# A change to a kernel

A Trainium2 kernel in Tile. Each change is traced through the code before it is run; then its result is given, and at the end why.

## The inputs

From the reference program:

~~~python
D_MODEL = 1024
BATCH = 1
SEQ = 512
DEPTH = 1
DEC_BATCH = 1
DEC_SEQ = 64
PAST_LEN = 512
CHUNK = 64
D_A = D_MODEL
D_B = D_MODEL
CONV_A_WIDTH = 3
CONV_B_WIDTH = 31
D_FF = 2816
D_IN = 3 * D_A + 2 * D_B + 2 * D_MODEL
EPS = 1e-6
kernel_name = "hybrid_streaming_conv_encoder_step"
_drawn_inputs = setup_inputs
def setup_inputs(seed: int = 0) -> dict:
    key = jax.random.key(seed)
    k = jax.random.split(key, 24)
    f32 = jnp.float32
    def nrm(kk, shape, scale):
        return jax.random.normal(kk, shape, f32) * scale
    def gain(kk, shape):
        return 1.0 + 0.02 * jax.random.normal(kk, shape, f32)
    L = DEPTH
    return {
        "x_prompt": nrm(k[0], (BATCH, SEQ, D_MODEL), 1.0),
        "x_sample": nrm(k[1], (DEC_BATCH, DEC_SEQ, D_MODEL), 1.0),
        "cache_conv_a": nrm(k[2], (L, DEC_BATCH, CONV_A_WIDTH - 1, D_A), 1.0),
        "cache_conv_b": nrm(k[3], (L, DEC_BATCH, CONV_B_WIDTH - 1, D_B), 1.0),
        "ffn1_norm": gain(k[4], (L, D_MODEL)),
        "ffn1_w_gate_up": nrm(k[5], (L, D_MODEL, 2 * D_FF), D_MODEL ** -0.5),
        "ffn1_w_down": nrm(k[6], (L, D_FF, D_MODEL), D_FF ** -0.5),
        "mix_norm": gain(k[7], (L, D_MODEL)),
        "w_in": nrm(k[8], (L, D_MODEL, D_IN), D_MODEL ** -0.5),
        "conv_a_w": nrm(k[9], (L, CONV_A_WIDTH, D_A), CONV_A_WIDTH ** -0.5),
        "conv_b_w": nrm(k[10], (L, CONV_B_WIDTH, D_B), CONV_B_WIDTH ** -0.5),
        "conv_b_bias": nrm(k[11], (L, D_B), 0.02),
        "conv_b_ln_g": gain(k[12], (L, D_B)),
        "conv_b_ln_b": nrm(k[13], (L, D_B), 0.02),
        "w_a_out": nrm(k[14], (L, D_A, D_MODEL), D_A ** -0.5),
        "w_b_out": nrm(k[15], (L, D_B, D_MODEL), D_B ** -0.5),
        "w_out": nrm(k[16], (L, D_MODEL, D_MODEL), D_MODEL ** -0.5),
        "ffn2_norm": gain(k[17], (L, D_MODEL)),
        "ffn2_w_gate_up": nrm(k[18], (L, D_MODEL, 2 * D_FF), D_MODEL ** -0.5),
        "ffn2_w_down": nrm(k[19], (L, D_FF, D_MODEL), D_FF ** -0.5),
        "final_norm": gain(k[20], (D_MODEL,)),
    }
def setup_inputs(seed=0):
    import zlib
    import numpy as np
    out = dict(_drawn_inputs(seed))
    spreads = {}
    factors = {'ffn1_norm': 4.79,
     'conv_b_bias': 5.01,
     'conv_b_ln_g': 46.387,
     'conv_b_ln_b': 45.075,
     'ffn2_norm': 8.0,
     'final_norm': 8.704,
     'cache_conv_a': 5.662}
    for name, (base, spread) in spreads.items():
        noise = np.random.default_rng([zlib.crc32(name.encode()), seed]).standard_normal(out[name].shape)
        drawn = base * np.exp(spread * noise) if base else spread * noise
        out[name] = __import__('jax').numpy.asarray(drawn.astype(out[name].dtype))
    for name, factor in factors.items():
        out[name] = (out[name] * factor).astype(out[name].dtype)
    return out
~~~

## The kernel

This version passes the check below.

~~~python
from contextlib import ExitStack
import concourse.bass as bass
import concourse.tile as tile
from concourse import mybir
from concourse._compat import with_exitstack
F32 = mybir.dt.float32
F32R = mybir.dt.float32r
I32 = mybir.dt.int32
AF = mybir.ActivationFunctionType
ALU = mybir.AluOpType
P = 128
D = 1024
KT = D // P
DFF = 2816
FT = DFF // P
SEQ = 512
DSEQ = 64
KU = KT // 2
T = SEQ + DSEQ
H = T // 2
EPS = 1e-6
WA, WB = 3, 31
HA, HB = WA - 1, WB - 1
LA = HA + SEQ + HA + DSEQ
LB = HB + SEQ + HB + DSEQ
R_N1, R_NM, R_N2, R_NF = 0, 1, 2, 3
R_CA = 4
R_CB = R_CA + WA
R_BIAS = R_CB + WB
R_LG, R_LB = R_BIAS + 1, R_BIAS + 2
R_HA = R_LB + 1
R_HB = R_HA + HA
NPAR = R_HB + HB
NHIST = 2 * HB + 2 * HA
GROUPS = (range(0, 5), range(5, 10), range(10, 16), range(16, FT))
LATE = range(3, KT)
HALVES = ((0, H), (H, T))
LATE_SPANS = (((0, 304),), ((304, T),))
FIRST_KS = (1, 3, 4)
WARM = 10
PLAIN = {"f1": 3, "f2": 1}
IN_TURN = (0, 4, 1, 5, 2, 6, 3, 7)
SIX = ((0, 0), (1, 0), (0, 1), (1, 1), (2, 0), (2, 1))
RAWS = 6
NS_COL, NS_LOAD = 1 / 2.4, 32 / 2.4
NS_EL, NS_OP = 1 / 0.96, 70
RAW_J = 3
AHEAD = 1500
class Ordered:
    def __init__(self, tc, engine, cost=None):
        self.tc, self.engine, self.cost, self.time = tc, engine, cost, 0.0
    def __getattr__(self, op):
        fn = getattr(self.engine, op)
        def call(*args, **kwargs):
            if self.cost is not None:
                self.time += self.cost(op, args[0], args[-1])
            return self.tc.keep_in_program_order(fn(*args, **kwargs))
        return call
def columns(ap):
    n = 1
    for size in ap.shape[1:]:
        n *= size
    return n
def dve_cost(op, out, _):
    n = columns(out)
    if op == "tensor_scalar":
        return n * NS_EL / 2 + 2 * NS_OP
    return n * NS_EL + NS_OP * (2 if op == "scalar_tensor_tensor" else 1)
def pe_cost(op, _, moving):
    return columns(moving) * NS_COL + NS_LOAD
@with_exitstack
def tile_encoder_step(
    ctx: ExitStack,
    tc: tile.TileContext,
    x, params, ffn1_gu, ffn1_dn, w_in, w_a_out, w_b_out, w_out, ffn2_gu, ffn2_dn,
    y, hist,
):
    nc = tc.nc
    pe, dve, sca, pool = (
        Ordered(tc, e, c)
        for e, c in (
            (nc.tensor, pe_cost), (nc.vector, dve_cost), (nc.scalar, None), (nc.gpsimd, None)
        )
    )
    cpool = ctx.enter_context(tc.tile_pool(name="cpool", bufs=1))
    wraw = ctx.enter_context(tc.tile_pool(name="wraw", bufs=RAWS))
    wsp = ctx.enter_context(tc.tile_pool(name="wsp", bufs=8))
    act = ctx.enter_context(tc.tile_pool(name="act", bufs=44))
    conv = ctx.enter_context(tc.tile_pool(name="conv", bufs=KT))
    tmp = ctx.enter_context(tc.tile_pool(name="tmp", bufs=6))
    rpool = ctx.enter_context(tc.tile_pool(name="rpool", bufs=1))
    mmps = ctx.enter_context(tc.tile_pool(name="mmps", bufs=4, space=bass.MemoryType.PSUM))
    uid = [0]
    def nm(s):
        uid[0] += 1
        return f"{s}_{uid[0]}"
    def atile(dt=F32, n=T):
        return act.tile([P, T], dt, tag="act", name=nm("act"))[:, :n]
    def gtile(dt=F32, n=LB):
        return conv.tile([P, 640], dt, tag="g", name=nm("g"))[:, :n]
    def utile(dt=F32, n=KU * P):
        return wsp.tile([P, KU * P], dt, tag="u", name=nm("u"))[:, :n]
    def wtile(dt=F32, n=LB - HB):
        return conv.tile([P, LB - HB], dt, tag="w", name=nm("w"), bufs=6)[:, :n]
    def ttile(dt=F32):
        return tmp.tile([P, T], dt, tag="tmp", name=nm("tmp"))
    def psum2():
        return mmps.tile([P, 2, 512], F32, tag="mm", name=nm("mm"))
    spare = []
    def bank():
        if not spare:
            t = psum2()
            spare.extend((t[:, 0, :], t[:, 1, :]))
        return spare.pop(0)
    def halves(ap):
        return ap.rearrange("p (s n) -> p s n", s=2)
    def half(ap, s):
        return ap[:, s * H : (s + 1) * H]
    ones = cpool.tile([P, P], F32, tag="ones", name="ones")
    pool.memset(ones, 1.0)
    ones_r = cpool.tile([P, P], F32R, tag="ones_r", name="ones_r")
    eps = cpool.tile([P, 1], F32, tag="eps", name="eps")
    pool.memset(eps, EPS)
    prm_src = params.rearrange("p (r j) -> p r j", j=KT)
    gains = cpool.tile([P, R_CA, KT], F32, tag="gains", name="gains")
    sca.dma_start(gains, prm_src[:, :R_CA, :])
    prm = cpool.tile([P, NPAR - R_CA, KT], F32, tag="prm", name="prm")
    hst = cpool.tile([P, KT, NHIST], F32, tag="hst", name="hst")
    X = [cpool.tile([P, T], F32, tag=f"x{j}", name=f"x{j}") for j in range(KT)]
    def table(func):
        t = cpool.tile([P, 1], F32, tag="table", name=nm("table"))
        sca.activation(t, eps, func)
    sca.copy(ones_r, ones)
    warm = psum2()
    for _ in range(WARM):
        pe.matmul(warm[:, 0, :P], ones, ones, start=True, stop=True)
    def par(j, r, n=1):
        return gains[:, r : r + n, j] if r < R_CA else prm[:, r - R_CA : r - R_CA + n, j]
    class Stream:
        def __init__(self, ahead):
            self.raws, self.last, self.loaded = [], [], []
            self.units, self.ready, self.ahead = [], {}, ahead
            self.added, self.begun, self.done = 0, 0, 0
            self.sums, self.eager = {}, False
        def raw(self, w, row0, k, col0):
            ap = w[0, row0 : row0 + k * P, col0 : col0 + P].rearrange("(k p) n -> p k n", p=P)
            self.raws.append((ap, k))
            self.last.append({})
            return len(self.raws) - 1
        def unit(self, src, k, home, low, sums=()):
            n = len(self.units)
            for s in (o for _, ops in sums for o in ops):
                if isinstance(s, int):
                    self.last[s]["added"] = n
            if isinstance(src, int):
                self.last[src]["begun" if low == "dma" else "done"] = n
            self.units.append((src, k, home, low, sums))
            return n
        def load(self, r):
            while len(self.loaded) <= r:
                ap, k = self.raws[len(self.loaded)]
                t = wraw.tile([P, KU, P], F32, tag="raw", name=nm("raw"))[:, :k, :]
                nc.sync.dma_start(t, ap)
                self.loaded.append(t)
        def load_ahead(self):
            while self.eager and len(self.loaded) < len(self.raws):
                r = len(self.loaded)
                if r >= RAWS and any(
                    n >= getattr(self, stage) for stage, n in self.last[r - RAWS].items()
                ):
                    break
                self.load(r)
        def source(self, s):
            if not isinstance(s, int):
                return self.sums[s]
            self.load(s)
            return self.loaded[s]
        def add(self):
            _, k, _, _, sums = self.units[self.added]
            for name, ops in sums:
                v = wtile(n=k * P).rearrange("p (k n) -> p k n", n=P)
                a, b = (self.source(o) for o in ops)
                dve.tensor_tensor(v, a, b, op=ALU.add)
                self.sums[name] = v
            self.added += 1
            self.load_ahead()
        def begin(self):
            n = self.begun
            src, k, home, how, _ = self.units[n]
            v = self.source(src)
            make = {"u": utile, "g": gtile, "act": atile}[home]
            hi, lo = (make(F32R, k * P).rearrange("p (k n) -> p k n", n=P) for _ in range(2))
            sca.copy(hi, v)
            if how == "dma":
                sca.mul(lo, hi.bitcast(F32), -1.0)
                pool.dma_start(lo.bitcast(F32), v, accum_op=ALU.add)
            self.ready[n] = (hi, lo)
            self.begun += 1
            self.load_ahead()
        def end(self, low=dve):
            n = self.done
            src, _, _, how, _ = self.units[n]
            if how != "dma":
                hi, lo = self.ready[n]
                low.tensor_tensor(lo, self.source(src), hi.bitcast(F32), op=ALU.subtract)
            self.done += 1
            self.load_ahead()
        def prep(self, low=dve):
            self.add()
            self.begin()
            self.end(low)
        def lead(self, n):
            self.load_ahead()
            n, total = n + self.ahead, len(self.units)
            while self.done < min(total, self.begun, n):
                self.end()
            while self.added < min(total, n + 2):
                self.add()
            while self.begun < min(total, n + 1):
                self.begin()
        def get(self, n):
            self.lead(n)
            while self.done <= n:
                self.end()
            return self.ready.pop(n)
    ws = Stream(6)
    plan = {}
    homes = [0]
    def home(other):
        homes[0] += 1
        return ("u", other)[homes[0] % 2]
    def plan_tile(name, w, row0, ks, col0, other, home_of=None):
        plan[name] = []
        for k in ks:
            r = ws.raw(w, row0, k, col0)
            plan[name].append(ws.unit(r, k, home_of or home(other), "dma"))
            row0 += k * P
    FIRST = [("f1", "g", 0), ("f1", "u", 0), ("f1", "g", 1)]
    def gu_col(part, i):
        return i * P + (DFF if part == "u" else 0)
    def plan_pair(f, gu, i):
        a21, a22, a11, a12 = (
            ws.raw(gu, h * KU * P, KU, gu_col(part, i)) for part in "ug" for h in range(2)
        )
        s1, s2, s3, s4 = (f"{f}{i}s{n}" for n in range(1, 5))
        plan[f, "s", i] = [
            ws.unit(src, KU, home("g"), low, sums)
            for src, low, sums in (
                (a11, "dma", ((s1, (a21, a22)),)),
                (s2, "dve", ((s2, (s1, a11)),)),
                (s1, "dve", ()),
                (s3, "dve", ((s3, (a11, a21)),)),
                (a12, "dma", ()),
                (s4, "dve", ((s4, (s2, a12)),)),
                (a22, "dma", ()),
            )
        ]
    def plan_ffn(f, gu, dn):
        for g, grp in enumerate(GROUPS):
            for i in grp:
                if i >= PLAIN[f]:
                    plan_pair(f, gu, i)
                    continue
                for part in "gu":
                    if (f, part, i) not in plan:
                        plan_tile((f, part, i), gu, 0, (KU, KU), gu_col(part, i), "g")
            n = len(grp)
            for j in range(KT):
                late = f == "f2" and grp[-1] == FT - 1 and j in LATE
                plan_tile(
                    (f, "d", g, j), dn, grp[0] * P, (n - n // 2, n // 2), j * P, "g",
                    "act" if late else None,
                )
    for name in FIRST:
        plan[name] = []
    row = 0
    for k in FIRST_KS:
        for name in FIRST:
            r = ws.raw(ffn1_gu, row, k, gu_col(*name[1:]))
            plan[name].append(ws.unit(r, k, "act", "dve"))
        row += k * P
    plan_ffn("f1", ffn1_gu, ffn1_dn)
    def plan_mixer(name, w, col):
        plan_tile(name, w, 0, (KU, KU), col, "act")
    for j in range(KT):
        for b in (4, 3):
            plan_mixer(("p", b, j), w_in, b * D + j * P)
    for j in range(KT):
        for b in (1, 2, 0):
            plan_mixer(("p", b, j), w_in, b * D + j * P)
    for j in range(KT):
        plan_mixer(("p", 5, j), w_in, 5 * D + j * P)
        plan_mixer(("ya", j), w_a_out, j * P)
    for j in range(KT):
        plan_mixer(("p", 6, j), w_in, 6 * D + j * P)
    for j in range(KT):
        plan_mixer(("yb", j), w_b_out, j * P)
    for j in IN_TURN:
        plan_mixer(("o", j), w_out, j * P)
    plan_ffn("f2", ffn2_gu, ffn2_dn)
    def mm(ps, w, kk, xs, first, last, spans=HALVES):
        (whi, wlo), (xh, xl) = w, xs
        parts = ((whi, xh), (whi, xl), (wlo, xh))
        for n, s in SIX:
            if s < len(spans):
                (a, b), (i, e) = parts[n], spans[s]
                pe.matmul(
                    ps[:, s, : e - i], a[:, kk, :], b[:, i:e],
                    start=first and n == 0, stop=last and n == 2,
                )
    def chunks(name):
        got = []
        for n in plan[name]:
            w = ws.get(n)
            got += [(w, kk) for kk in range(ws.units[n][1])]
        return got
    work = []
    behind = []
    def fill():
        while work and dve.time < pe.time - AHEAD:
            work.pop(0)()
    def take():
        while behind:
            ready, then = behind.pop(0)
            dve.time = max(dve.time, ready)
            then()
    early = {}
    def product(name, xs, then=None, order=None, got=None):
        if name in early:
            return early.pop(name)[:, :, :H]
        ps = psum2()
        if order or got:
            got = got or chunks(name)
            for n, k in enumerate(order or range(len(xs))):
                mm(ps, *got[k], xs[k], n == 0, n == len(xs) - 1)
        else:
            k = 0
            for n in plan[name]:
                w = ws.get(n)
                for kk in range(ws.units[n][1]):
                    mm(ps, w, kk, xs[k], k == 0, k == len(xs) - 1)
                    k += 1
        take()
        if then is None:
            dve.time = max(dve.time, pe.time)
            return ps[:, :, :H]
        fill()
        behind.append((pe.time, lambda: then(ps[:, :, :H])))
    def both(names, xs):
        ps = [psum2() for _ in names]
        ws_ = [chunks(name) for name in names]
        for k in range(len(xs)):
            for p, w in zip(ps, ws_):
                mm(p, *w[k], xs[k], k == 0, k == len(xs) - 1)
        return [p[:, :, :H] for p in ps]
    def high(v):
        hi = atile(F32R)
        sca.copy(hi, v)
        return hi
    def low(v, hi):
        lo = atile(F32R)
        dve.tensor_tensor(lo, v, hi.bitcast(F32), op=ALU.subtract)
        return lo
    def low_by_dma(v, hi):
        lo = atile(F32R)
        sca.mul(lo, hi.bitcast(F32), -1.0)
        pool.dma_start(lo.bitcast(F32), v, accum_op=ALU.add)
        return lo
    def split(v):
        hi = high(v)
        return hi, low(v, hi)
    def split_scaled(v, g):
        hi, lo = atile(F32R), atile(F32R)
        sca.activation(hi, v, AF.Copy, scale=g)
        dve.scalar_tensor_tensor(lo, v, g, hi.bitcast(F32), op0=ALU.mult, op1=ALU.subtract)
        return hi, lo
    class Sum:
        def __init__(self):
            self.acc = rpool.tile([P, T], F32, tag="acc", name=nm("acc"), bufs=2)
            self.n, self.last, self.pending, self.terms = 0, None, [], None
        def square(self, v, by=sca, span=slice(0, T)):
            self.n += 1
            out = (self.acc if self.n == 1 else ttile())[:, span]
            if by is sca:
                by.activation(out, v[:, span], AF.Square)
            else:
                by.tensor_tensor(out, v[:, span], v[:, span], op=ALU.mult)
            if self.n == KT:
                self.last = out
            elif self.n > 1:
                self.pending.append((out, span))
        def add(self, e):
            if self.pending:
                v, span = self.pending.pop(0)
                e.tensor_tensor(self.acc[:, span], self.acc[:, span], v, op=ALU.add)
        def plain(self, v):
            self.n += 1
            if self.n == 1:
                dve.tensor_copy(self.acc, v)
            elif self.n < KT:
                dve.tensor_tensor(self.acc, self.acc, v, op=ALU.add)
            else:
                self.last = v
        def gather(self, span=slice(0, T)):
            acc, hi, lo = (v[:, span] for v in (self.acc, ttile(F32R), ttile(F32R)))
            dve.tensor_tensor(acc, acc, self.last, op=ALU.add)
            sca.copy(hi, acc)
            dve.tensor_tensor(lo, acc, hi.bitcast(F32), op=ALU.subtract)
            self.terms = [(ones_r, hi), (ones_r, lo)]
        def total(self, spans=HALVES):
            p = psum2()
            span = slice(spans[0][0], spans[-1][1])
            terms = self.terms or [(ones, self.acc[:, span]), (ones, self.last)]
            for s, (i, e) in enumerate(spans):
                for n, (one, v) in enumerate(terms):
                    pe.matmul(
                        p[:, s, : e - i], one, v[:, i - span.start : e - span.start],
                        start=n == 0, stop=n == 1,
                    )
            n = spans[0][1] - spans[0][0]
            return p[:, :, :n] if len(spans) == 2 else p[:, 0, :n]
    def rstd(total, spans=HALVES):
        a, t = ttile(), ttile()
        r = rpool.tile([P, T], F32, tag="r", name=nm("r"), bufs=2)
        tot = total.total(spans)
        span = slice(spans[0][0], spans[-1][1])
        shaped = halves if len(spans) == 2 else (lambda v: v)
        a, t, y = a[:, span], t[:, span], r[:, span]
        dve.tensor_scalar(shaped(a), tot, 1.0 / D, EPS, op0=ALU.mult, op1=ALU.add)
        sca.activation(y, a, AF.Abs_reciprocal_sqrt)
        dve.scalar_tensor_tensor(t, y, -0.5, y, op0=ALU.mult, op1=ALU.mult)
        dve.tensor_tensor(t, t, a, op=ALU.mult)
        dve.scalar_tensor_tensor(y, t, 1.5, y, op0=ALU.add, op1=ALU.mult)
        return r
    class Forms:
        def __init__(self, r_g):
            self.r_g, self.b, self.t, self.parts = r_g, {}, {}, {}
        def scale(self, p):
            self.b[p] = [wtile(n=T) for _ in range(2)]
            for b, j in zip(self.b[p], (p, p + KU)):
                sca.activation(b, X[j], AF.Copy, scale=par(j, self.r_g))
        def combine(self, p):
            (b1, b2), (c, d) = self.b.pop(p), (ttile() for _ in range(2))
            for out, a, b, op in (
                (half(c, 0), half(b1, 0), half(b1, 1), ALU.subtract),
                (half(c, 1), half(b2, 1), half(c, 0), ALU.add),
                (half(d, 0), half(b1, 1), half(b2, 1), ALU.subtract),
                (half(d, 1), half(b2, 0), half(c, 1), ALU.subtract),
            ):
                dve.tensor_tensor(out, a, b, op=op)
            self.t[p] = [(v, high(v)) for v in (c, d)]
        def split(self, p, by_dma=False):
            self.parts[p] = [
                (hi, (low_by_dma if by_dma else low)(v, hi)) for v, hi in self.t.pop(p)
            ]
        def operands(self, xg):
            first, second = (
                [(half(hi, s), half(lo, s)) for hi, lo in xg] for s in range(2)
            )
            t1, t2, t3, t4 = (
                [(half(hi, s), half(lo, s)) for hi, lo in (self.parts[p][i] for p in range(KU))]
                for i in range(2) for s in range(2)
            )
            return first[:KU], t2, t1, t3, first[KU:], second[KU:], t4
    ss = Sum()
    xg = []
    def load(j):
        nc.sync.dma_start(X[j], x[j * P : (j + 1) * P, :])
    def begin(j):
        xg.append(split_scaled(X[j], par(j, R_N1)))
    def weights(lo=dve):
        for _ in FIRST:
            ws.prep(lo)
    def squares(*js):
        for j in js:
            ss.square(X[j], pool if j in (0, 2, 4) else sca)
    load(0)
    begin(0)
    squares(0)
    weights()
    load(1)
    begin(1)
    weights()
    load(2)
    load(3)
    begin(2)
    begin(3)
    squares(1, 2)
    weights(pool)
    for j in range(4, KT):
        load(j)
    ss.add(dve)
    ss.add(dve)
    squares(3)
    begin(4)
    begin(5)
    ss.add(dve)
    squares(5, 4)
    ss.add(dve)
    ss.add(dve)
    begin(6)
    begin(7)
    squares(6, 7)
    ss.add(dve)
    ws.eager = True
    for _ in range(4):
        ws.prep()
    forms1 = Forms(R_N1)
    forms1.scale(0)
    forms1.scale(1)
    forms1.combine(0)
    nc.sync.dma_start(prm, prm_src[:, R_CA:, :])
    table(AF.Abs_reciprocal_sqrt)
    first = {name: psum2() for name in FIRST}
    firstw = {}
    for name in FIRST:
        firstw[name] = []
        for n in plan[name]:
            w = ws.ready.pop(n)
            firstw[name] += [(w, kk) for kk in range(ws.units[n][1])]
    for k in range(KT):
        if k == KT - 1:
            R1 = rstd(ss)
        for name in FIRST:
            w, kk = firstw[name][k]
            mm(first[name], w, kk, xg[k], k == 0, k == KT - 1)
    early.update(first)
    name = ("f1", "u", 1)
    ps = product(name, xg)
    early[name] = ps
    def split_early(p):
        one.split(p, by_dma=True)
    def update(j, ps, R=None):
        x = halves(X[j])
        if R is None:
            dve.scalar_tensor_tensor(x, ps, 0.5, x, op0=ALU.mult, op1=ALU.add)
        else:
            t = halves(ttile())
            dve.scalar_tensor_tensor(t, ps, 0.5, halves(R), op0=ALU.mult, op1=ALU.mult)
            dve.tensor_tensor(x, x, t, op=ALU.add)
    def ffn(f, xg, sums, finish, forms, R=None, todo=()):
        todo = list(todo)
        rest = []
        def plain(i, hs):
            nonlocal R
            t, up = ttile(), (f, "u", i)
            ps = product((f, "g", i), xg, order=IN_TURN if f == "f2" and i == 0 else None)
            got = None if up in early else chunks(up)
            if R is None:
                R = rstd(sums)
            ups = product(up, xg, got=got)
            hs.append(None)
            at = len(hs) - 1
            def gate():
                dve.tensor_tensor(halves(t), ps, halves(R), op=ALU.mult)
                sca.activation(t, t, AF.Silu)
            def hidden():
                dve.tensor_tensor(halves(t), ups, halves(t), op=ALU.mult)
                hs[at] = high(t)
            def parts():
                hs[at] = hs[at], low(t, hs[at])
            if f == "f2":
                rest.extend((gate, hidden, parts))
                return
            gate()
            forming()
            hidden()
            parts()
            forming()
            if i < 2:
                for n in plan[f, "gu"[i], 2]:
                    ws.lead(n)
        def forming():
            if todo:
                for step, p in todo.pop(0):
                    step(p)
        def pair(i, hs, last):
            qu, uu, t, cu = (ttile() for _ in range(4))
            q1, u2, u3, u4 = half(qu, 0), half(qu, 1), half(uu, 0), half(uu, 1)
            q = []
            def q7():
                dve.tensor_tensor(u3, q[3], u2, op=ALU.add)
                dve.tensor_tensor(half(cu, 1), u3, q[2], op=ALU.subtract)
            def gate():
                dve.tensor_tensor(half(t, 1), q[5], u4, op=ALU.add)
                dve.tensor_tensor(t, t, R, op=ALU.mult)
                sca.activation(t, t, AF.Silu)
            steps = (
                lambda: sca.copy(q1, q[0]),
                lambda: dve.tensor_tensor(u2, q[1], q1, op=ALU.subtract),
                lambda: dve.tensor_tensor(u4, q[2], u2, op=ALU.subtract),
                q7,
                lambda: dve.tensor_tensor(half(t, 0), q[4], q1, op=ALU.add),
                gate,
            )
            for n, xs in enumerate(bs):
                w = ws.get(plan[f, "s", i][n])
                q.append(bank()[:, :H])
                for k in range(KU):
                    (whi, wlo), (xh, xl) = w, xs[k]
                    for m, (l, r) in enumerate(((whi, xh), (whi, xl), (wlo, xh))):
                        pe.matmul(
                            q[n], l[:, k, :], r, start=k == m == 0, stop=k == KU - 1 and m == 2
                        )
                if n > 0:
                    steps[n - 1]()
                if rest:
                    rest.pop(0)()
            hs.append(None)
            at = len(hs) - 1
            def up():
                if last:
                    dve.tensor_tensor(t, t, R, op=ALU.mult)
                dve.tensor_tensor(half(cu, 0), q[6], u3, op=ALU.add)
            def hidden():
                dve.tensor_tensor(cu, cu, t, op=ALU.mult)
                hs[at] = high(cu)
            def parts():
                hs[at] = hs[at], low(cu, hs[at])
            rest.extend((up, hidden, parts))
        for g, grp in enumerate(GROUPS):
            hs = []
            for i in grp:
                if i < PLAIN[f]:
                    plain(i, hs)
                    continue
                if i == PLAIN[f]:
                    bs = forms.operands(xg)
                pair(i, hs, grp[-1] == FT - 1)
            while rest:
                rest.pop(0)()
            spare.clear()
            if grp[-1] < FT - 1:
                for j, ps in enumerate(both([(f, "d", g, j) for j in range(2)], hs)):
                    update(j, ps, R)
                for j in range(2, KT):
                    update(j, product((f, "d", g, j), hs), R)
            else:
                finish(g, hs)
    def finish1(g, hs):
        table(AF.Abs_reciprocal_sqrt)
        ps = both([("f1", "d", g, j) for j in range(2)], hs)
        for j in range(KT):
            update(j, ps[j] if j < 2 else product(("f1", "d", g, j), hs))
            nxg.append(split_scaled(X[j], par(j, R_NM)))
            nss.square(X[j])
            nss.add(dve)
    nss, nxg = Sum(), []
    one = forms1
    ffn(
        "f1", xg, ss, finish1, one, R1,
        (
            ((split_early, 0), (one.scale, 2), (one.combine, 1)),
            ((split_early, 1), (one.scale, 3), (one.combine, 2)),
            ((one.split, 2), (one.combine, 3)),
            ((one.split, 3),),
        ),
    )
    ss, xg = nss, nxg
    ss.gather()
    def gate(ps, t, dst, h):
        for d0, s, n0, n in ((h, 0, 0, H), (h + H, 1, 0, SEQ - H), (2 * h + SEQ, 1, SEQ - H, DSEQ)):
            dve.tensor_tensor(
                dst[:, d0 : d0 + n], ps[:, s, n0 : n0 + n], t[:, s * H + n0 : s * H + n0 + n],
                op=ALU.mult,
            )
    def history(dst, h, j, r_h):
        pool.memset(dst[:, :h], 0.0)
        pool.tensor_copy(dst[:, h + SEQ : 2 * h + SEQ], par(j, r_h, h))
    def keep_history(src, h, length, j, col):
        pool.tensor_copy(hst[:, j, col : col + h], src[:, SEQ : SEQ + h])
        pool.tensor_copy(hst[:, j, col + h : col + 2 * h], src[:, length - h : length])
    STRETCHES = lambda h: ((0, 0, SEQ), (SEQ, h + SEQ, DSEQ))
    lnsum = Sum()
    C = []
    def taps_of(j, G):
        N = LB - HB
        w = []
        def first():
            w.extend(wtile(n=N) for _ in range(2))
            sca.activation(
                w[0], G[:, :N], AF.Identity, scale=par(j, R_CB), bias=par(j, R_BIAS)
            )
            sca.activation(w[1], G[:, 1 : 1 + N], AF.Copy, scale=par(j, R_CB + 1))
        def tap(k):
            v = w[k % 2]
            dve.scalar_tensor_tensor(
                v, G[:, k : k + N], par(j, R_CB + k), v, op0=ALU.mult, op1=ALU.add
            )
        def total():
            c = G[:, :T]
            for o, i, n in STRETCHES(HB):
                dve.tensor_tensor(
                    c[:, o : o + n], w[0][:, i : i + n], w[1][:, i : i + n], op=ALU.add
                )
            C.append(c)
        work.insert(max(0, len(work) - 6), first)
        work.extend((lambda k=k: tap(k)) for k in range(2, WB))
        work.append(total)
        work.append(lambda: lnsum.plain(C[j]))
    def scaled(js, R):
        ts = [ttile() for _ in js]
        his = []
        for j, t in zip(js, ts):
            dve.scalar_tensor_tensor(t, X[j], par(j, R_NM), R, op0=ALU.mult, op1=ALU.mult)
            his.append(high(t))
        return [(hi, low(t, hi)) for hi, t in zip(his, ts)]
    R = None
    xn = []
    gates = {}
    def gate_b(j, raw):
        def then(ps):
            t = gates[j] = ttile()
            if raw:
                dve.tensor_tensor(halves(t), ps, halves(R), op=ALU.mult)
                sca.activation(t, t, AF.Sigmoid)
                dve.tensor_tensor(t, t, R, op=ALU.mult)
            else:
                sca.activation(halves(t), ps, AF.Sigmoid)
        return then
    def value_b(j):
        G = gtile()
        history(G, HB, j, R_HB)
        def then(ps):
            gate(ps, gates.pop(j), G, HB)
            keep_history(G, HB, LB, j, 0)
            taps_of(j, G)
        return then
    for j in range(KT):
        raw = j < RAW_J
        xs = xg if raw else xn
        product(("p", 4, j), xs, gate_b(j, raw))
        if R is None:
            R = rstd(ss)
        if raw:
            xn.extend(scaled(range(3 * j, min(KT, 3 * j + 3)), R))
        product(("p", 3, j), xs, value_b(j))
    xg = xn
    AB = []
    def c_of(j):
        def then(ps):
            t = gates[j] = ttile()
            sca.copy(halves(t), ps)
        return then
    def cv_of(j):
        G = wtile(n=LA)
        history(G, HA, j, R_HA)
        def then(ps):
            gate(ps, gates.pop(j), G, HA)
            keep_history(G, HA, LA, j, 2 * HB)
            N = LA - HA
            w = gates[j] = wtile(n=N)
            sca.activation(w, G[:, 0:N], AF.Copy, scale=par(j, R_CA))
            for k in range(1, WA):
                dve.scalar_tensor_tensor(
                    w, G[:, k : k + N], par(j, R_CA + k), w, op0=ALU.mult, op1=ALU.add
                )
        return then
    def b_of(j):
        def then(ps):
            w, a = gates.pop(j), ttile()
            for d0, s, n0, n, i in (
                (0, 0, 0, H, 0), (H, 1, 0, SEQ - H, H), (SEQ, 1, SEQ - H, DSEQ, HA + SEQ)
            ):
                dve.tensor_tensor(
                    a[:, d0 : d0 + n], ps[:, s, n0 : n0 + n], w[:, i : i + n], op=ALU.mult
                )
            AB.append(split(a))
        return then
    for j in range(KT):
        for b, of in ((1, c_of), (2, cv_of), (0, b_of)):
            product(("p", b, j), xg, of(j))
    M, SGB, BA = [], [], []
    def center(j, mu):
        dve.tensor_tensor(C[j], C[j], mu, op=ALU.subtract)
        var.square(C[j])
        var.add(dve)
    def swish(i, RL, sig={}):
        if i < KT:
            dve.tensor_tensor(C[i], C[i], RL, op=ALU.mult)
            sig[i] = ttile()
            sca.activation(sig[i], C[i], AF.Sigmoid, scale=par(i, R_LG), bias=par(i, R_LB))
        j = i - 1
        if 0 <= j < KT:
            dve.tensor_scalar(
                C[j], C[j], par(j, R_LG), par(j, R_LB), op0=ALU.mult, op1=ALU.add
            )
            dve.tensor_tensor(sig[j], sig[j], C[j], op=ALU.mult)
            BA.append(high(sig[j]))
        j = i - 2
        if 0 <= j < KT:
            BA[j] = (BA[j], low(sig[j], BA[j]))
    def ga_of(j):
        def then(ps):
            t = gates[j] = ttile()
            sca.activation(halves(t), ps, AF.Sigmoid)
        return then
    def ya_of(j):
        def then(ps):
            m = atile() if j < 4 else wtile(n=T)
            dve.tensor_tensor(halves(m), ps, halves(gates.pop(j)), op=ALU.mult)
            M.append(m)
        return then
    stage, held = [0], [0]
    def advance():
        nonlocal var, mu, RL
        if stage[0] == 0 and len(C) == KT and not work:
            lnsum.gather()
        elif stage[0] == 1:
            mu = ttile()
            sca.mul(halves(mu), lnsum.total(), 1.0 / D)
            var = Sum()
            work.extend((lambda i=i: center(i, mu)) for i in range(KT))
        elif stage[0] == 2 and not work:
            var.gather()
        elif stage[0] == 3 and not held[0]:
            held[0] = 1
            return
        elif stage[0] == 3:
            RL = rstd(var)
        else:
            return
        stage[0] += 1
    var = mu = RL = None
    for j in range(KT):
        if j == 5:
            while len(C) < KT:
                work.pop(0)()
        product(("p", 5, j), xg, ga_of(j))
        advance()
        product(("ya", j), AB, ya_of(j))
        advance()
    take()
    sca.dma_start(hist.rearrange("(j p) n -> p j n", p=P), hst)
    while stage[0] < 4:
        while work:
            work.pop(0)()
        advance()
    work.extend((lambda i=i: swish(i, RL)) for i in range(KT + 2))
    def gb_of(j):
        def then(ps):
            while work and j >= 2 and len(BA) < j - 1:
                work.pop(0)()
            sg = wtile(n=T) if j < 2 else gtile(n=T)
            sca.activation(halves(sg), ps, AF.Sigmoid)
            SGB.append(sg)
        return then
    for j in range(KT):
        product(("p", 6, j), xg, gb_of(j))
    while work:
        work.pop(0)()
    take()
    MS = []
    for j in range(KT):
        ps = product(("yb", j), BA)
        dve.tensor_tensor(halves(SGB[j]), ps, halves(SGB[j]), op=ALU.mult)
        dve.tensor_tensor(M[j], M[j], SGB[j], op=ALU.add)
        MS.append(split(M[j]))
    ss = Sum()
    xg = [None] * KT
    forms = Forms(R_N2)
    table(AF.Abs_reciprocal_sqrt)
    for n, j in enumerate(IN_TURN):
        ps = product(("o", j), MS)
        dve.tensor_tensor(halves(X[j]), ps, halves(X[j]), op=ALU.add)
        xg[j] = split_scaled(X[j], par(j, R_N2))
        ss.square(X[j])
        ss.add(dve)
        p = n // 2
        if n % 2:
            forms.scale(p)
        elif p > 0:
            forms.combine(p - 1)
            if p > 1:
                forms.split(p - 2)
    ss.gather()
    forms.combine(KU - 1)
    forms.split(KU - 2)
    forms.split(KU - 1)
    def finish2(g, hs):
        fsum = Sum()
        table(AF.Abs_reciprocal_sqrt)
        ps = both([("f2", "d", g, j) for j in range(2)], hs)
        for j in range(LATE[0]):
            update(j, ps[j] if j < 2 else product(("f2", "d", g, j), hs))
            fsum.square(X[j])
            fsum.add(dve)
        late = {}
        ydst = y.rearrange("(q a p) t -> q p a t", a=2, p=P)
        ys = {}
        def gained(j, span):
            n = span.stop - span.start
            q, a = j // 2, j % 2
            if a == 0:
                ys[q] = gtile(n=2 * n).rearrange("p (a n) -> p a n", a=2)
            sca.activation(ys[q][:, a, :], X[j][:, span], AF.Copy, scale=par(j, R_NF))
        def put(spans, engine, queues):
            i, e = spans[0]
            RF = rstd(fsum, spans)[:, i:e].unsqueeze(1).broadcast_to((P, 2, e - i))
            for q in range(KT // 2):
                engine.tensor_tensor(ys[q], ys[q], RF, op=ALU.mult)
                queues[q % 2].dma_start(ydst[q, :, :, i:e], ys[q])
        for n, spans in enumerate(LATE_SPANS):
            i, e = spans[0]
            span = slice(i, e)
            fsum.n = LATE[0]
            for j in LATE:
                if n == 0:
                    late[j] = chunks(("f2", "d", g, j))
                ps = psum2()
                for k, (w, kk) in enumerate(late[j]):
                    mm(ps, w, kk, hs[k], k == 0, k == len(hs) - 1, spans)
                xj = X[j][:, span]
                dve.scalar_tensor_tensor(
                    xj, ps[:, 0, : e - i], 0.5, xj, op0=ALU.mult, op1=ALU.add
                )
                if n > 0 and j == LATE[0]:
                    put(LATE_SPANS[0], pool, (nc.sync, nc.sync))
                    fsum.terms = None
                fsum.square(X[j], span=span)
                fsum.add(dve)
                if j == LATE[0]:
                    for b in range(LATE[0]):
                        gained(b, span)
                gained(j, span)
            if n == 0:
                fsum.gather(span)
        put(spans, dve, (nc.sync, sca))
    ffn("f2", xg, ss, finish2, forms)
_WEIGHTS = [
    'ffn1_w_gate_up', 'ffn1_w_down', 'w_in', 'w_a_out', 'w_b_out', 'w_out', 'ffn2_w_gate_up',
    'ffn2_w_down',
]
def kernel(**inputs):
    import numpy as _np
    import concourse.bacc as _bacc
    import concourse.tile as _tile
    from concourse import mybir as _mybir
    from concourse.bass_utils import run_bass_kernel_spmd as _run
    def rows(name):
        return _np.asarray(inputs[name]).reshape(-1, D)
    x = _np.ascontiguousarray(_np.concatenate([rows('x_prompt'), rows('x_sample')]).T)
    params = _np.concatenate([rows(n) for n in (
        'ffn1_norm', 'mix_norm', 'ffn2_norm', 'final_norm', 'conv_a_w', 'conv_b_w', 'conv_b_bias',
        'conv_b_ln_g', 'conv_b_ln_b', 'cache_conv_a', 'cache_conv_b')])
    params = _np.ascontiguousarray(
        params.reshape(NPAR, KT, P).transpose(2, 0, 1)).reshape(P, NPAR * KT)
    nc = _bacc.Bacc("TRN2", target_bir_lowering=False, num_devices=1)
    arrays, args = {}, []
    given = {'x': x, 'params': params}
    given.update((n, _np.ascontiguousarray(inputs[n])) for n in _WEIGHTS)
    for name, a in given.items():
        arrays[f"in_{name}_dram"] = a
        args.append(nc.dram_tensor(f"in_{name}_dram", a.shape, _mybir.dt.from_np(a.dtype), kind="ExternalInput").ap())
    for name, shape in (("y", (D, T)), ("hist", (D, NHIST))):
        args.append(nc.dram_tensor(f"out_{name}_dram", shape, F32, kind="ExternalOutput").ap())
    with _tile.TileContext(nc) as tc:
        tile_encoder_step(tc, *args)
    r = _run(nc, [arrays], core_ids=[0]).results[0]
    y = _np.ascontiguousarray(r["out_y_dram"].T)
    hist = _np.ascontiguousarray(r["out_hist_dram"].T)[None, None]
    b, a = 2 * HB, 2 * HB + HA
    return (
        y[None, :SEQ], y[None, SEQ:],
        hist[:, :, b:a], hist[:, :, :HB], hist[:, :, a:], hist[:, :, HB:b],
    )
~~~

## The check

Each version is built for the chip and then run in the instruction-level simulator with its race detector on. The run must end, and the outputs must be finite and agree with the reference within bounds. A version can fail by a data race, a semaphore race, a deadlock, NaN or inf, wrong values, a read of memory that it has not written, or a refusal by the build. The simulator fills memory that was never written with NaN and refuses most reads of bytes that still belong to an earlier tile. Tile gives a tile its slot at its first write; tiles of one tag take their slots in the order in which the code first writes them, while other ready work may be reordered; a deadlock over slots is found when the kernel is built.

## Change 1, to the kernel above

~~~diff
--- before.py
+++ after.py
@@ -41,6 +41,18 @@
 PLAIN = {"f1": 3, "f2": 1}
 IN_TURN = (0, 4, 1, 5, 2, 6, 3, 7)
 SIX = ((0, 0), (1, 0), (0, 1), (1, 1), (2, 0), (2, 1))
+BACK = ((0, 0), (1, 0), (1, 1), (0, 1), (2, 1), (2, 0))
+PAIRED = ((0, 0), (1, 0), (0, 1), (1, 1), (2, 1), (2, 0))
+BY_TILE = tuple((k, m) for k in range(KU) for m in range(3))
+SAME_INPUT = tuple((k, m) for k in range(KU) for m in (0, 2, 1))
+TO_AND_FRO = tuple((k, m) for k in range(KU) for m in ((1, 0, 2), (2, 0, 1))[k % 2])
+LOW_LAST = tuple((k, m) for ms in ((0, 1), (2,)) for k in range(KU) for m in ms)
+BY_PART = tuple((k, m) for m in range(3) for k in range(KU))
+LOW_FIRST = tuple((k, m) for k in range(KU) for m in (2, 0, 1))
+TWELVE = {
+    "f1": (BY_TILE, SAME_INPUT, TO_AND_FRO, LOW_LAST),
+    "f2": (BY_PART, LOW_FIRST, SAME_INPUT, TO_AND_FRO),
+}
 RAWS = 6
 NS_COL, NS_LOAD = 1 / 2.4, 32 / 2.4
 NS_EL, NS_OP = 1 / 0.96, 70
@@ -298,10 +310,10 @@
     for j in IN_TURN:
         plan_mixer(("o", j), w_out, j * P)
     plan_ffn("f2", ffn2_gu, ffn2_dn)
-    def mm(ps, w, kk, xs, first, last, spans=HALVES):
+    def mm(ps, w, kk, xs, first, last, spans=HALVES, six=SIX):
         (whi, wlo), (xh, xl) = w, xs
         parts = ((whi, xh), (whi, xl), (wlo, xh))
-        for n, s in SIX:
+        for n, s in six:
             if s < len(spans):
                 (a, b), (i, e) = parts[n], spans[s]
                 pe.matmul(
@@ -338,7 +350,8 @@
             for n in plan[name]:
                 w = ws.get(n)
                 for kk in range(ws.units[n][1]):
-                    mm(ps, w, kk, xs[k], k == 0, k == len(xs) - 1)
+                    six = {("p", 1): BACK, ("p", 2): BACK, ("p", 0): BACK, ("p", 6): PAIRED}
+                    mm(ps, w, kk, xs[k], k == 0, k == len(xs) - 1, six=six.get(name[:2], SIX))
                     k += 1
         take()
         if then is None:
@@ -574,7 +587,7 @@
             if todo:
                 for step, p in todo.pop(0):
                     step(p)
-        def pair(i, hs, last):
+        def pair(i, hs, last, twelve):
             qu, uu, t, cu = (ttile() for _ in range(4))
             q1, u2, u3, u4 = half(qu, 0), half(qu, 1), half(uu, 0), half(uu, 1)
             q = []
@@ -596,12 +609,11 @@
             for n, xs in enumerate(bs):
                 w = ws.get(plan[f, "s", i][n])
                 q.append(bank()[:, :H])
-                for k in range(KU):
-                    (whi, wlo), (xh, xl) = w, xs[k]
-                    for m, (l, r) in enumerate(((whi, xh), (whi, xl), (wlo, xh))):
-                        pe.matmul(
-                            q[n], l[:, k, :], r, start=k == m == 0, stop=k == KU - 1 and m == 2
-                        )
+                whi, wlo = w
+                for at, (k, m) in enumerate(twelve):
+                    xh, xl = xs[k]
+                    l, r = ((whi, xh), (whi, xl), (wlo, xh))[m]
+                    pe.matmul(q[n], l[:, k, :], r, start=at == 0, stop=at == len(twelve) - 1)
                 if n > 0:
                     steps[n - 1]()
                 if rest:
@@ -626,7 +638,7 @@
                     continue
                 if i == PLAIN[f]:
                     bs = forms.operands(xg)
-                pair(i, hs, grp[-1] == FT - 1)
+                pair(i, hs, grp[-1] == FT - 1, TWELVE[f][g])
             while rest:
                 rest.pop(0)()
             spare.clear()
~~~

### Trace

1. The diff, hunk by hunk.
 - The constants hunk adds the six-step orders `BACK` and `PAIRED`, the twelve-step orders from `BY_TILE` to `LOW_FIRST`, and the table `TWELVE`. It touches no memory.
 - `mm` takes `six=SIX` and walks it. It touches the `mm` PSUM tiles, banks s=0 and s=1, columns 0:288.
 - `product` picks `BACK` for ("p",1), ("p",2), ("p",0) and `PAIRED` for ("p",6).
 - `pair` takes `twelve`, and its matmul loop over `k, m` becomes one loop with `start=at == 0` and `stop=at == len(twelve) - 1`. It touches the single banks from `bank()`.
 - The call passes `TWELVE[f][g]`.
 - No pool, tag, shape or DMA changes.

2. Constants. Is every order a complete set? KU = 4, so k runs 0..3.
 - `BY_TILE` is (0,0),(0,1),(0,2),(1,0)...(3,2), twelve pairs.
 - `SAME_INPUT` takes m in 0,2,1 for each k.
 - `TO_AND_FRO` gives k=0: 1,0,2; k=1: 2,0,1; k=2: 1,0,2; k=3: 2,0,1. That is twelve pairs without repetition.
 - `LOW_LAST` has eight pairs with m in 0,1, then four with m=2.
 - `BY_PART` has four pairs for each m, and `LOW_FIRST` takes m in 2,0,1.
 
 Each is a permutation of the twelve. `KU` is defined above the new lines, so the generators evaluate at import. Each list in `TWELVE` has four entries, matching the four `GROUPS`.

3. The pair loop. Which matmul opens the group? In f1, g=0, i=3 with `BY_TILE`, at=0 is whi·xh with start=True and at=11 carries stop. In f1, g=2 with `TO_AND_FRO`, at=0 is (0,1), whi·xl, and start=True sits on that matmul. In f2, g=1 with `LOW_FIRST`, at=0 is (0,2), wlo·xh, again with start=True. The flag is bound to position, so it is always issued first in its bank. The Trainium skill's PSUM page says that the first matmul of a group must clear the bits and the others must not, and TensorE matmuls complete in program order. Each of the seven products has its own bank, because `bank()` pops whole 512-column banks, so one start cannot clear another group's bits. This is sound.

4. Is `at` clobbered? `for at, (k, m) in enumerate(twelve)` ends at 11, and then `hs.append(None)` and `at = len(hs) - 1` rebind it. `hidden` and `parts` close over this call's `at`, and they enter `rest` only after the rebinding. A later `pair` call has its own frame. During the loop, `rest.pop(0)()` runs closures from earlier frames, whose `at` is untouched. The lambdas in `steps` read `q`, not `k` or `m`. The name is safe.

5. Operands in the pair loop. `whi, wlo = w` follows `ws.get(...)`, and `get` runs `end()` until `done > n`, so both parts have been written in program text before any order reads wlo first. `xs[k]` is a pair of half views from `operands`, and every list has four entries. The operand types and shapes are those of the old loop. No new slot wait appears, since all twelve matmuls still follow the same `get`.

6. The selection in `product`. `name[:2]` of ("p", 1, j) is ("p", 1) and hits. ("ya", j)[:2] is ("ya", j), which misses and falls to `SIX`. ("f1","u",1)[:2] is ("f1","u"), also `SIX`. Calls with `order` or `got` take the other branch and keep `SIX`. So `BACK` serves 24 products and `PAIRED` serves 8.

7. `PAIRED` with the flags of `mm`: `start=first and n == 0, stop=last and n == 2`. Here n is the part number, not the position. In bank s=0 the order is n = 0, 1, 2. In bank s=1 it is (0,1),(1,1),(2,1), so n = 0, 1, 2 as well. At k=0 the start matmul is first in both banks, and at k=7 the stop is last in both. The swap at the end moves only (2,1) before (2,0), which are in different banks. This order keeps its sums.

8. `BACK` = (0,0),(1,0),(1,1),(0,1),(2,1),(2,0). Bank s=0 sees n = 0, 1, 2, which is sound. Bank s=1 sees n = 1, 0, 2. For ("p",1,0) at k=0, `first` is True:
 - (0,0): whi·xh into bank 0, start=True.
 - (1,0): whi·xl into bank 0, start=False.
 - (1,1): whi·xl into bank 1, start=False. This is the new tile's first write to that bank.
 - (0,1): whi·xh into bank 1, start=True.
 - (2,1) and (2,0): both start=False.
 
 So bank 1 is opened without a start, and the start comes one matmul later.

9. What does the (1,1) matmul meet in bank 1? `mmps` has 4 slots of two banks, all eight banks. Every slot was used many times before the mixer. For ("p",1,0) the slot was last held by an earlier ("p",3/4,j) product, whose matmuls wrote `ps[:, 1, :288]` on all 128 partitions and left the written-bits set on those columns. VectorE and ScalarE reads do not clear bits. Nothing between clears them: the (0,0) start clears only its own 2 KiB bank, since the zero region is one bank. The skill's rule for a matmul without the first flag is to add where the bit is set. The (1,1) matmul therefore takes the previous tile's 288 columns as an addend, bytes the new tile has not written.

10. Does the old content survive? (0,1) at k=0 has start=True, so it clears the bits of bank 1 and overwrites columns 0:288. The stale sum vanishes, and with it the wanted term whi[0]·xl[0] for tokens 288..575. At k=1 `first` is False, so (1,1),(0,1),(2,1) all add properly; k=4 and k=7 are the same. The stop at k=7 is on n=2, last in bank 1. The final value lacks one low-order term of 24, in projections 0, 1 and 2. This repeats for all eight j. The loss reaches the conv-a caches, whose last columns are in the second half, and the branch feeding `AB`. Its size is a fraction of the float32r rounding, so it is small but finite.

11. Ordering around the stale access. Is it also a race? The new tile's first write waits for the earlier holder's readers through the tile release. TensorE completes matmuls in order. The access is ordered, so what remains is whose bytes are accumulated onto, then the dropped term.

12. Weighing. The twelve-step orders, `PAIRED` and the names hold. `BACK` is faulty on every schedule: at k=0 the second bank's first matmul accumulates with set bits onto another tile's bytes, and the later start discards a needed partial product. The stale read is met first, at ("p",1,0), and a simulator that follows the written-bits and refuses reads of an earlier tile's bytes should stop there. If it lets the accumulate pass as a mere write, the missing term gives wrong values, possibly small enough to slip under the bounds. The forecast is a refused read of another tile's data, with wrong values as the alternative.

Verdict before the run: it reads memory that it has not written, or goes out of bounds (chance of passing: 16 in 100).

### Result

The version read memory that it had not written, or went out of bounds.

~~~text
RuntimeError: Attempt to read data for psum tensor mm_1184_6576 (id: 125) accessed memory that's potentially conflicting with
  - mm_1150_6273 (line 120, id: 121)
~~~

## Trying a fix

Step 9 found this fault. Counting `psum2` calls from 1 puts id 125, mm_1184_6576, at ("p", 1, 0); id 121, mm_1150_6273, is ("p", 4, 6), four tiles earlier in the four-slot pool. `BACK` stays; `mm` must place its flags by each bank's issue order.

~~~diff
--- before.py
+++ after.py
@@ -317,7 +317,8 @@
             if s < len(spans):
                 (a, b), (i, e) = parts[n], spans[s]
+                turns = [m for m, t in six if t == s]
                 pe.matmul(
                     ps[:, s, : e - i], a[:, kk, :], b[:, i:e],
-                    start=first and n == 0, stop=last and n == 2,
+                    start=first and n == turns[0], stop=last and n == turns[-1],
                 )
     def chunks(name):
~~~

With `BACK`, bank 1 now takes its start on (1, 1), so that write overwrites, and (0, 1) and (2, 1) add to it; no term is lost. `SIX` and `PAIRED` keep their old flags, as do the one-span calls. No tile or slot changes. The twelve-step orders already ran in the first FFN before the refusal, but the second FFN's had not been reached; their positional flags and complete sets leave only a small risk. Chance of passing: 95 in 100.

The patched version passed the check.

The pass confirms that moving the start to the first matmul of each bank stops the refusal, and that the second FFN's orders run. It cures the fault: the first (1, 1) now overwrites, and all terms remain. It gives up nothing of the change and adds no wait. A `BACK` with (0, 1) ahead of (1, 1) would also serve, at the cost of that order. The patched version was not run on a chip.

## Why change 1 failed

The rule that decides is on the Trainium skill's PSUM page: a matmul without the first flag accumulates where the written-bit is set. The refusal of the earlier tile's bytes is the checker's. Before the change, `SIX` put n = 0 first in both banks, so a start tied to the part also fell on the first matmul.

By that page a chip would raise no error and would lose the term too; whether the loss exceeds the bounds was not run.

The trace in hindsight. The forecast before the first run was right. Step 8 found the unopened bank, step 9 the set bits and step 10 the lost term; step 12 put the refused read first. Step 1 is false where it gives `mm` "columns 0:288": with `LATE_SPANS` it writes 304 and 272 columns. That does not bear on the fault.

The result settles step 12's doubt whether the checker treats the accumulate as a read. It does not show how large the lost term is, nor whether it would break the bounds. No step rested on left-out lines.

To carry over. When a change reorders the matmuls of an accumulation group, list the order separately for each PSUM bank and check that the start flag falls on the first matmul issued there. A flag tied to an operand's index rather than its position must be rechecked for every new order.
